# Two-layer trunk: S5 scan and retention, windowed attention, and MLPs

A Trainium2 kernel in Tile, and a series of changes to it. Each change is traced through the code, then its result is given.

The kernel runs an even layer (an S5 state-space scan beside retention), an odd attention layer and an MLP after each, on 256 tokens of width 2048. Every GEMM takes its 512 by 512 weight chunks in the order of `worder`; `wload` brings each in by sync DMA and splits it into float32r `whi` and `wlo`, and `mm3` adds three products in a PSUM bank. Side work is registered with `at(tick, phase, fn)` and traced by `pre`, `mid` and `post` as phases 0, 1 and 2 of a tick, each list in the order of registration. The S5 steps fill `self.G` unit by unit, `s5_scan` runs the recurrence in place, and `stage` copies from it for the output products. Engines are ordered by dependencies taken from the accesses in traced order, and tiles of one tag share a fixed number of slots.

## The inputs

The reference program's inputs, by name, type and shape:

~~~text
x: float32 [1, 256, 2048]
ln_g: float32 [2, 2, 2048]
ln_b: float32 [2, 2, 2048]
mlp_w1: float32 [2, 2048, 8192]
mlp_w2: float32 [2, 8192, 2048]
even_w_in: float32 [1, 2048, 5120]
even_w_out: float32 [1, 2048, 2048]
s5_lambda_re: float32 [1, 2, 64, 64]
s5_lambda_im: float32 [1, 2, 64, 64]
s5_log_step: float32 [1, 2, 64]
s5_b_re: float32 [1, 2, 64, 64, 16]
s5_b_im: float32 [1, 2, 64, 64, 16]
s5_c_re: float32 [1, 2, 64, 16, 64]
s5_c_im: float32 [1, 2, 64, 16, 64]
s5_d: float32 [1, 64, 16]
s5_w_glu: float32 [1, 1024, 1024]
s5_b_glu: float32 [1, 1024]
ret_log_decay: float32 [1, 2, 4]
odd_w_in: float32 [1, 2048, 3072]
odd_w_out: float32 [1, 2048, 2048]
attn_sink: float32 [1, 16]
~~~

## The kernel

This version passes the check below. Parts that the changes do not touch are left out, as marked.

~~~python
import math
from contextlib import ExitStack
import numpy as np
import concourse.bass as bass
import concourse.bacc as bacc
import concourse.tile as tile
from concourse import mybir
from concourse.bass_utils import run_bass_kernel_spmd
F32 = mybir.dt.float32
F32R = mybir.dt.float32r
I32 = mybir.dt.int32
AF = mybir.ActivationFunctionType
ALU = mybir.AluOpType
AX = mybir.AxisListType
PSUM = bass.MemoryType.PSUM
DRAM = bass.MemoryType.DRAM
D = 2048
L = 256
FF = 8192
ALPHA = float(4.0 ** 0.25)
NG = FF // 1024
C_ID = 0
C_RC = 128
C_RS = C_RC + 256
C_DF = C_RS + 256
C_OC = C_DF + 512
C_OS = C_OC + 32
C_BAND = C_OS + 32
C_D16 = C_BAND + 512
C_END = C_D16 + 16
MAGIC = 12582912.0
# ... lines 32 to 38 left out
def unit(d, q):
    return q // 4 * 32 + d * 16 + q % 4 * 4
class Trunk:
    def __init__(self, tc, I, out):
        self.tc = tc
        self.nc = tc.nc
        self.I = I
        self.out = out
    def ps(self):
        return self.pp.tile([128, 512], F32, name="ps", tag="ps")
    def tt(self, o, a, b, op):
        self.nc.vector.tensor_tensor(o, a, b, op=op)
    def mul(self, o, a, b):
        self.tt(o, a, b, ALU.mult)
    def add(self, o, a, b):
        self.tt(o, a, b, ALU.add)
    def sub(self, o, a, b):
        self.tt(o, a, b, ALU.subtract)
    def ts(self, o, a, s1, op0, s2=None, op1=None):
        if s2 is None:
            self.nc.vector.tensor_scalar(o, a, s1, None, op0=op0)
        else:
            self.nc.vector.tensor_scalar(o, a, s1, s2, op0=op0, op1=op1)
    def stt(self, o, a, s, b, op0, op1):
        self.nc.vector.scalar_tensor_tensor(o, a, s, b, op0=op0, op1=op1)
    def split(self, hi, lo, src):
        self.nc.scalar.copy(hi, src)
        self.sub(lo, src, hi.bitcast(F32))
    def rsqrt(self, out, v, eps, w):
        ve = self.sm.tile([128, w], F32, name="rs_ve", tag="rs_ve")
        self.ts(ve, v, eps, ALU.add)
        self.nc.gpsimd.tensor_tensor(out, ve, self.mhalf[:, 0:w], op=ALU.pow)
    def load(self, dst, src):
        with self.tc.issue_after(self.last):
            self.nc.sync.dma_start(dst, src)
    def weight_order(self):
        r4, r2 = range(4), range(2)
# ... lines 76 to 79 left out
        for l in r2:
# ... lines 81 to 83 left out
            for g in range(NG + 1):
                if g < NG:
                    o += [("mlp_w1", l, n, kc) for n in (2 * g, 2 * g + 1) for kc in r4]
                if g > 0:
                    o += [("mlp_w2", l, 2 * g - 2 + kc, n) for n in r4 for kc in r2]
        return o
    OA, B0, B1, B2 = 3, 16, 22, 32
    LG, KL, LB, AH, LP = 4, 3, 3, 3, 5
    S4, AS, AT, AO = 6, 0, 6, 8
    IN0, SCAN, OUT0 = 7, 28, 17
    TD, VD, WD, KN, LM, LO, TO, SY, LY, BB = 3, 6, 7, 7, 9, 16, 17, 19, 21, 14
    ODD_OUT = [(0, 0), (0, 1), (0, 2), (1, 0), (1, 1), (1, 2), (0, 3), (1, 3), (2, 0), (2, 1), (2, 2), (2, 3)]
    def weights(self, name, *idx):
        while len(self.wready) <= self.ahead and self.wnext < len(self.worder):
            nm, *ix = self.worder[self.wnext]
            self.wnext += 1
            src = self.I[nm]
            for i in ix:
                src = src[i]
            self.wready.append(((nm, *ix), self.wload(src)))
        key, (ws, self.after) = self.wready.pop(0)
        assert key == (name, *idx), (key, name, idx)
        return ws
    def wload(self, src):
        nc = self.nc
        raw = self.wp.tile([128, 4, 512], F32, name="wraw", tag="wraw")
        for part in ((slice(0, 2), slice(2, 4)) if self.wnext == 1 else (slice(0, 4),)):
            self.last = nc.sync.dma_start(raw[:, part], src[:, part]).ins
        res = []
        for b in range(2):
            pool = self.wpools[self.wcount % len(self.wpools)]
            self.wcount += 1
            hi = pool.tile([128, 2, 512], F32R, name="whi", tag="whi")
            lo = pool.tile([128, 2, 512], F32R, name="wlo", tag="wlo")
            src = raw[:, 2 * b:2 * b + 2, :]
            c = nc.scalar.copy(hi, src).ins
            d = nc.vector.tensor_tensor(lo, src, hi.bitcast(F32), op=ALU.subtract).ins
            res += [(hi[:, 0, :], lo[:, 0, :]), (hi[:, 1, :], lo[:, 1, :])]
        return res, (c, d)
    def mm3(self, o, a, b, first, last):
        nc = self.nc
        (ah, al), (bh, bl) = a, b
        nc.tensor.matmul(o, lhsT=ah, rhs=bh, start=first, stop=False)
        nc.tensor.matmul(o, lhsT=ah, rhs=bl, start=False, stop=False)
        nc.tensor.matmul(o, lhsT=al, rhs=bh, start=False, stop=last)
    def at(self, tick, phase, fn):
        self.plan.setdefault((tick, phase), []).append(fn)
    def run_phase(self, phase):
        with ExitStack() as st:
            for k in range(2):
                if self.OA >> k & 1 and self.after:
                    st.enter_context(self.tc.issue_after(self.after[k]))
            for fn in self.plan.pop((self.t, phase), ()):
                fn()
    def pre(self):
        self.t += 1
        self.run_phase(0)
    def mid(self):
        self.run_phase(1)
    def post(self):
        self.run_phase(2)
    def gemm_n(self, lhs, seq, nk, wsrc, evac):
        pss, done = {}, {}
        for n, kc in seq:
            ws = self.weights(*wsrc(n, kc))
            self.pre()
            if n not in pss:
                pss[n], done[n] = [self.ps(), self.ps()], 0
            for kk in range(4):
                if kk == 2:
                    self.mid()
                for m in range(2):
                    self.mm3(pss[n][m], lhs(kc * 4 + kk, m), ws[kk],
                             done[n] == 0 and kk == 0, done[n] == nk - 1 and kk == 3)
            done[n] += 1
            self.post()
# ... lines 160 to 162 left out
    def gemm_ms(self, lhs, ns, nk, wsrc, evac):
        ws = {}
        for m in range(2):
            for n in ns:
                ps = self.ps()
                for kc in range(nk):
                    if m == 0:
                        ws[n, kc] = self.weights(*wsrc(n, kc))
                    self.pre()
                    for kk in range(4):
                        if kk == 2:
                            self.mid()
                        self.mm3(ps, lhs(kc * 4 + kk, m), ws[n, kc][kk],
                                 kc == 0 and kk == 0, kc == nk - 1 and kk == 3)
                    self.post()
# ... lines 178 to 200 left out
    def new_xT(self):
        self.xh = [self.gp.tile([128, 8, 256], F32R, name="xh", tag="s8") for _ in range(2)]
        self.xl = [self.gp.tile([128, 8, 256], F32R, name="xl", tag="s8") for _ in range(2)]
    def xT_chunk(self, src, m, c):
        ps = self.ps()
        for j in range(4):
            self.nc.tensor.transpose(ps[:, j * 128:(j + 1) * 128], src[:, j * 128:(j + 1) * 128], self.ident)
        ps = ps.rearrange("p (a b) -> p a b", a=4)
        k0 = (c % 2) * 4
        t = slice(m * 128, m * 128 + 128)
        self.split(self.xh[c // 2][:, k0:k0 + 4, t], self.xl[c // 2][:, k0:k0 + 4, t], ps)
    def x_lhs(self, k, m):
        t = slice(m * 128, m * 128 + 128)
        return self.xh[k // 8][:, k % 8, t], self.xl[k // 8][:, k % 8, t]
    def x_rhs(self, k):
        return self.xh[k // 8][:, k % 8, :], self.xl[k // 8][:, k % 8, :]
    def ln_params(self, pool, tags, l, i, final=False):
        def rows():
            self.lng = pool.tile([128, D], F32, name="lng", tag=tags[0])
            self.load(self.lng, self.I["ln_g"][l, i].partition_broadcast(128))
            self.lnb = pool.tile([128, D], F32, name="lnb", tag=tags[1])
            self.load(self.lnb, self.I["ln_b"][l, i].partition_broadcast(128))
        self.ln_rows = rows
        if final:
            rows()
            return
        self.lnT = self.sm.tile([128, 2, 16], F32, name="lnT", tag="lnT")
        self.load(self.lnT, self.I["ln_T"][l, i])
    def ln_stats(self, m, c):
        if c == 0:
            self.st[m] = self.sm.tile([128, 4, 6], F32, name="st", tag="st")
        self.nc.vector.bn_stats(self.st[m][:, c, :], self.acc[:, m, c * 512:(c + 1) * 512])
    def ln_chunk(self, m, c, mv, rstd):
# ... lines 234 to 238 left out
        v = self.scr[0].tile([128, 4, 128], F32, name="lnv", tag=self.scr[1])
# ... lines 240 to 246 left out
    def ln_gain(self, m, c):
        cs = slice(c * 512, (c + 1) * 512)
        a = self.acc[:, m, cs]
        self.mul(a, a, self.lng[:, cs])
        self.add(a, a, self.lnb[:, cs])
    def ln_apply(self, m, final=False, later=0):
        nc = self.nc
        mv = self.sm.tile([128, 2], F32, name="mv", tag="mv")
        nc.vector.bn_aggr(mv, self.st[m].rearrange("p a b -> p (a b)"))
        rstd = self.sm.tile([128, 1], F32, name="rstd", tag="rstd")
# ... lines 257 to 271 left out
    def evac_acc(self, m, n, ps, alpha):
        a = self.acc[:, m, n * 512:(n + 1) * 512]
        if alpha:
            self.stt(a, a, ALPHA, ps, ALU.mult, ALU.add)
        else:
            self.add(a, ps, a)
    def mlp(self, l, hp, final):
        nc = self.nc
        def up(g):
            hh = hp.tile([128, 8, 256], F32R, name="hh", tag="hh")
            hl = hp.tile([128, 8, 256], F32R, name="hl", tag="hl")
            def sq(ps):
                r = hp.tile([128, 512], F32, name="r", tag="r")
                s = hp.tile([128, 512], F32, name="s", tag="s")
                nc.scalar.activation(r, ps, AF.Relu)
                nc.gpsimd.tensor_tensor(s, r, r, op=ALU.mult)
                return s
            def evac_t(n, t, ps):
                s = sq(ps.rearrange("p a b -> p (a b)")).rearrange("p (a b) -> p a b", a=2)
                f = (n % 2) * 4 + t * 2
                self.split(hh[:, f:f + 2, :], hl[:, f:f + 2, :], s)
            def evac_n(n, m, ps):
                s = sq(ps)
                def tr():
                    pt = self.ps()
                    for i in range(4):
                        nc.tensor.transpose(pt[:, i * 128:(i + 1) * 128], s[:, i * 128:(i + 1) * 128], self.ident)
                    t = slice(m * 128, m * 128 + 128)
                    self.split(hh[:, 0:4, t], hl[:, 0:4, t], pt.rearrange("p (a b) -> p a b", a=4))
                self.at(self.t + 2, 0, tr)
# ... lines 302 to 311 left out
            def lhs(k, m):
                t = slice(m * 128, m * 128 + 128)
                return hh[:, k, t], hl[:, k, t]
            def evac(n, m, ps):
                self.evac_acc(m, n, ps, g == 0)
                if last:
                    self.ln_stats(m, n)
                    if n == 3:
                        self.ln_apply(m, final, self.LG)
# ... lines 321 to 326 left out
        for g in range(NG):
            H = up(g)
# ... lines 329 to 335 left out
    def s5_tmp(self, nm):
        i = ("ex_x", "ex_n", "ex_r", "ex_q", "ex_s", "step", "y", "em1", "mag", "th").index(nm)
        if self.tmps[i // 4] is None:
            self.tmps[i // 4] = self.ep.tile([128, 4, 64], F32, name="tmps", tag="s1")
        return self.tmps[i // 4][:, i % 4, :]
    def s5_expm1(self, x, out_e=None, out_m1=None):
        t = self.s5_tmp
        xc, n, r, q, s = t("ex_x"), t("ex_n"), t("ex_r"), t("ex_q"), t("ex_s")
# ... lines 344 to 358 left out
    def cmul(self, o, x, y, t):
        (o_r, o_i), (x_r, x_i), (y_r, y_i) = o, x, y
        self.mul(t[0], x_r, y_r)
        self.mul(t[1], x_i, y_i)
        self.sub(o_r, t[0], t[1])
        self.mul(t[0], x_r, y_i)
        self.mul(t[1], x_i, y_r)
        self.add(o_i, t[0], t[1])
    def s5_params(self):
# ... lines 368 to 370 left out
        lam = ep.tile([128, 3, 64], F32, name="lam", tag="s1")
# ... lines 372 to 403 left out
        self.pw = ep.tile([128, 3, 9, 64], F32, name="pw", tag="pw")
# ... lines 405 to 417 left out
        self.z = ep.tile([128, 2, 64], F32, name="z", tag="s1")
# ... lines 419 to 427 left out
        for base, lo, cnt in ((1, 2, 1), (2, 3, 2), (4, 5, 4)):
            tt = [ep.tile([128, cnt, 64], F32, name=f"pwt{i}", tag="s1") for i in range(2)]
# ... lines 430 to 433 left out
        self.a8 = ep.tile([128, 2, 2, 64], F32, name="a8", tag="a8")
        nc.scalar.copy(self.a8[:, 0, 0, :], pw[:, 0, 8, :])
        nc.scalar.copy(self.a8[:, 1, 1, :], pw[:, 0, 8, :])
        nc.scalar.copy(self.a8[:, 0, 1, :], pw[:, 1, 8, :])
        nc.scalar.mul(self.a8[:, 1, 0, :], pw[:, 1, 8, :], -1.0)
        self.add(pw[:, 2], pw[:, 0], pw[:, 1])
        self.sub(pw[:, 1], pw[:, 1], pw[:, 0])
        yield
    def s5_bbar(self):
        b = self.b_in
        self.bb = bb = self.gp.tile([128, 2, 64, 16], F32, name="bb", tag="s8")
        for h in range(4):
            cs = slice(16 * h, 16 * h + 16)
            tt = [self.ep.tile([128, 16, 16], F32, name=f"bbt{i}", tag="s2") for i in range(2)]
            z = tuple(self.z[:, r, cs].unsqueeze(2).to_broadcast([128, 16, 16]) for r in range(2))
            self.cmul((bb[:, 0, cs], bb[:, 1, cs]), (b[:, 0, cs], b[:, 1, cs]), z, tt)
            yield
    def s5_pow(self, r, c0, k0, rev):
        a = self.pw[:, r, k0:k0 + 8, c0:c0 + 4]
        if rev:
            a = a[:, ::-1, :]
        return a.rearrange("p k q -> p q k").unsqueeze(3).to_broadcast([128, 4, 8, 16])
    def s5_prod(self, o, x, c0, k0, rev, conj):
        ep = self.ep
        sm = self.sm.tile([128, 4, 16], F32, name="xs", tag="xs", bufs=1)
        self.add(sm, x[:, 0], x[:, 1])
        t = [ep.tile([128, 4, 8, 16], F32, name=f"xt{i}", tag="s2") for i in range(2)]
        xb = [a.unsqueeze(2).to_broadcast([128, 4, 8, 16]) for a in (x[:, 0], x[:, 1], sm)]
        re, dif, tot = (self.s5_pow(r, c0, k0, rev) for r in range(3))
        f = lambda a: a.rearrange("p a b c -> p (a b c)")
        o0, o1 = (o[:, r].rearrange("p a b -> p (a b)") for r in range(2))
# ... lines 465 to 469 left out
        if conj:
            self.stt(o1, o1, -1.0, f(t[1]), ALU.mult, ALU.subtract)
        else:
            self.add(o1, o1, f(t[1]))
    def s5_in(self, d, q, tick, vtick):
        nc, ep = self.nc, self.ep
        c0 = unit(d, q)
        st = {}
        def make():
            st["F"] = Fm = ep.tile([128, 2, 4, 128], F32, name="Fm", tag="s4")
            self.s5_prod(Fm, self.bb[:, :, c0:c0 + 4], c0, 1, d == 0, False)
        def trans():
            st["T"] = FT = ep.tile([128, 8, 128], F32, name="FT", tag="s4")
            for r in range(2):
                ps = self.ps()
                for i in range(4):
                    nc.tensor.transpose(ps[:, i * 128:(i + 1) * 128], st["F"][:, r, i, :], self.ident)
                nc.scalar.copy(FT[:, r * 4:r * 4 + 4, :], ps.rearrange("p (a b) -> p a b", a=4))
        def state():
            ps = self.ps()
            V = ps[:, 0:256].rearrange("p (r h n) -> p r h n", r=2, h=2)
            FT = st["T"].rearrange("p (r i) x -> p r i x", r=2)
            for h in range(2):
                for i in range(4):
                    nc.tensor.matmul(V[32 * i:32 * i + 32, :, h, :],
                                     lhsT=self.U[:, (q * 4 + i) * 2 + h, :],
                                     rhs=FT[:, :, i, h * 64:(h + 1) * 64], start=True, stop=True)
            st["V"] = Vs = ep.tile([128, 2, 2, 64], F32, name="Vs", tag="s1")
            nc.scalar.copy(Vs.rearrange("p r h n -> p (r h n)"), ps[:, 0:256])
        def turn():
            ps = self.ps()
            for r in range(2):
                nc.tensor.transpose(ps[:, r * 128:(r + 1) * 128], st["V"][:, r].rearrange("p h n -> p (h n)"), self.ident)
            src = ps[:, 0:256].rearrange("p (r i j) -> p r i j", r=2, i=4)
            if d == 1:
                src = src[:, :, :, ::-1]
            nc.scalar.copy(self.G[:, :, c0:c0 + 4, :], src)
        self.at(tick, 0, make)
        self.at(tick + self.TD // 3, self.TD % 3, trans)
        self.at(tick + self.VD // 3, self.VD % 3, state)
        self.at(tick + self.WD // 3, self.WD % 3, turn)
    def s5_scan(self, half, j0, j1):
        ep = self.ep
        ps = slice(32 * half, 32 * half + 32)
        a8 = self.a8[:, :, :, ps]
        G = self.G[:, :, ps, :]
        for j in range(j0, j1):
            t = ep.tile([128, 2, 2, 32], F32, name="sc1", tag="sc1")
            p = G[:, :, :, j - 1].unsqueeze(2).to_broadcast([128, 2, 2, 32])
            self.mul(t, p, a8)
            for x in range(2):
                self.add(G[:, :, :, j], G[:, :, :, j], t[:, x])
    def s5_out(self, q, tick):
        nc, ep = self.nc, self.ep
        st = {"E": [None, None], "c": [None, None]}
        def load_c(d):
            st["c"][d] = c = ep.tile([128, 2, 4, 16], F32, name="c", tag="s1")
            self.load(c, self.I["s5_c"][:, :, unit(d, q):unit(d, q) + 4])
        def make(d):
            c0 = unit(d, q)
            st["E"][d] = Em = ep.tile([128, 2, 4, 128], F32, name="Em", tag="s4")
            self.s5_prod(Em, st["c"][d], c0, 0, d == 1, True)
        def stage(d):
            c0 = unit(d, q)
            S = self.stg[d]
            for h in range(2):
                hs = slice(h * 64, (h + 1) * 64)
                kb = (0 if d == 0 else 64) + 16 * h
                nc.scalar.copy(S[hs, :, :, kb:kb + 16], self.bb[hs, :, c0:c0 + 4])
                yb = (32 if d == 0 else 0) + 32 * h
                if d == 0:
                    nc.scalar.copy(S[hs, :, :, yb + 1:yb + 32], self.G[hs, :, c0:c0 + 4, 0:31])
                else:
                    nc.scalar.copy(S[hs, :, :, yb:yb + 31], self.G[hs, :, c0:c0 + 4, 30::-1])
        def mm(d):
            if d == 0:
                st["YK"] = self.ps()
            YK, S = st["YK"], self.stg[d]
            for i in range(4):
                for r in range(2):
                    w = 128 if d == 0 and r == 0 else 96
                    nc.tensor.matmul(YK[:, i * 128 + 32 * d:i * 128 + 32 * d + w],
                                     lhsT=st["E"][d][:, r, i, :], rhs=S[:, r, i, 0:w],
                                     start=(d == 0 and i == 0 and r == 0),
                                     stop=(d == 1 and i == 3 and r == 1))
            if d == 1:
                YK = YK.rearrange("p (i x) -> p i x", i=4)
                st["KT"] = KT = ep.tile([128, 2, 4, 32], F32, name="KT", tag="s1")
                for e in range(2):
                    nc.scalar.copy(KT[:, e], YK[:, :, 96 * e:96 * e + 32])
                st["y1"] = y1 = ep.tile([128, 4, 64], F32, name="y1", tag="s1")
                nc.scalar.copy(y1, YK[:, :, 32:96])
        def kern():
            kt = self.ps()
            for d in range(2):
                nc.tensor.transpose(kt[:, d * 128:(d + 1) * 128],
                                    st["KT"][:, d].rearrange("p a b -> p (a b)"), self.ident)
            kc = ep.tile([128, 240], F32, name="kc", tag="s1")
            nc.scalar.copy(kc[:, 0:128], kt[:, 128:256])
            nc.scalar.copy(kc[:, 128:240], kt[:, 16:128])
            mid = kc[:, 112:128]
            self.add(mid, kt[:, 0:16], mid)
            self.stt(mid, self.d16, self.s5d[:, q:q + 1], mid, ALU.mult, ALU.add)
            st["kd"] = kd = self.dp.tile([128, 240], F32, name="kd", tag="kd", bufs=3)
            nc.gpsimd.dma_start(kd, kc)
        def load_m():
            st["M"] = Mt = ep.tile([128, 8, 128], F32, name="Mt", tag="s4")
            kv = st["kd"].rearrange("(g c) x -> c g x", g=8)
            for s in range(8):
                nc.gpsimd.dma_start(Mt[16 * s:16 * s + 16], kv[:, :, (7 - s) * 16:(7 - s) * 16 + 128])
        def local():
            yl = self.ps()
            for g in range(8):
                a, i = g // 4, g % 4
                nc.tensor.matmul(yl[32 * i:32 * i + 32, a * 128:(a + 1) * 128], lhsT=self.U[:, q * 8 + g, :],
                                 rhs=st["M"][:, g, :], start=True, stop=True)
            st["yl"] = ys = ep.tile([128, 256], F32, name="ys", tag="s1")
            nc.scalar.copy(ys, yl[:, 0:256])
        def total():
            yl = self.ps()
            for a in range(2):
                nc.tensor.transpose(yl[:, a * 128:(a + 1) * 128], st["yl"][:, a * 128:(a + 1) * 128], self.ident)
            yv = ep.tile([128, 256], F32, name="yv", tag="s1")
            self.add(yv, yl[:, 0:256], st["y1"].rearrange("p a b -> p (a b)"))
            nc.scalar.activation(yv, yv, AF.Gelu_apprx_tanh)
            st["yv"] = yv
        def store_y():
            yv = st["yv"]
            st["yd"] = yd = self.dp.tile([128, 256], F32, name="yd", tag="yd", bufs=3)
            ydv = yd.rearrange("(g c) (t j) -> t c g j", g=8, t=8)
            for t in range(8):
                nc.sync.dma_start(ydv[t], yv[16 * t:16 * t + 16].rearrange("p (g j) -> p g j", g=8))
        def load_y():
            if q == 0:
                self.yg = self.gp.tile([128, 8, 256], F32, name="yg", tag="s8")
            nc.gpsimd.dma_start(self.yg[:, q, :], st["yd"])
        for d in range(2):
            self.at(tick + d - 1, 0, lambda d=d: load_c(d))
            self.at(tick + d, 0, lambda d=d: (make(d), stage(d)))
            self.at(tick + d, 2, lambda d=d: mm(d))
        for d, fn in ((self.KN, kern), (self.LM, load_m), (self.LO, local), (self.TO, total), (self.SY, store_y), (self.LY, load_y)):
            self.at(tick + d // 3, d % 3, fn)
    def s5_load_u(self, half):
        nc = self.nc
        if half == 0:
            self.U = self.gp.tile([128, 64, 32], F32, name="U", tag="s8")
        uv = self.u_dr[half].rearrange("(g c) (s j) -> s c g j", c=16, s=8)
        for s in range(8):
            nc.sync.dma_start(self.U[16 * s:16 * s + 16, 32 * half:32 * half + 32, :], uv[s])
    def s5_plan(self, t0):
        nc, ep = self.nc, self.ep
        def start():
            self.G = self.gp.tile([128, 2, 64, 32], F32, name="G", tag="s16")
            self.stg = []
            for d in range(2):
                S = ep.tile([128, 2, 4, 128 - 32 * d], F32, name=f"stg{d}", tag=f"stg{d}")
                nc.gpsimd.memset(S, 0.0)
                self.stg.append(S)
        self.at(t0, 0, start)
        i = 0
        for half in range(2):
            for d in range(2):
                for q in range(4 * half, 4 * half + 4):
                    self.s5_in(d, q, t0 + i, t0 + i + 1)
                    i += 1
        for half in range(2):
            a = t0 + 8 * half + self.SCAN // 3
            for k in range(8):
                self.at(a + k, self.SCAN % 3, lambda half=half, k=k: self.s5_scan(half, max(1, 4 * k), 4 * k + 4))
        e0 = t0 + self.OUT0
        for q in range(8):
            self.s5_out(q, e0 + 2 * q)
    def glu_in(self, c):
        if c == 0:
            self.yh = self.gp.tile([128, 8, 256], F32R, name="yh", tag="s8")
            self.yl = self.gp.tile([128, 8, 256], F32R, name="yl", tag="s8")
        cs = slice(2 * c, 2 * c + 2)
        self.split(self.yh[:, cs, :], self.yl[:, cs, :], self.yg[:, cs, :])
    def glu(self):
        nc, ep, gp = self.nc, self.ep, self.gp
        self.sh = gp.tile([128, 8, 256], F32R, name="sh", tag="s8")
        self.sl = gp.tile([128, 8, 256], F32R, name="sl", tag="s8")
        def evac(n, t, ps):
            f = n * 4 + t * 2
            sg = ep.tile([128, 2, 256], F32, name="sg", tag="s2")
            p = ep.tile([128, 2, 256], F32, name="sp", tag="s2")
            for i in range(2):
                nc.scalar.activation(sg[:, i, :], ps[:, i, :], AF.Sigmoid, bias=self.bglu[:, f + i:f + i + 1])
                self.mul(p[:, i, :].rearrange("p (j t) -> p t j", t=8),
                         sg[:, i, :].rearrange("p (t j) -> p t j", t=8),
                         self.yg[:, f + i, :].rearrange("p (t j) -> p t j", t=8))
            self.split(self.sh[:, f:f + 2, :], self.sl[:, f:f + 2, :], p)
        for n in range(2):
            self.gemm_t(lambda k: (self.yh[:, k, :], self.yl[:, k, :]), n, 2,
                        lambda n, kc: ("w_glu", n, kc), evac)
    def ret_rot(self, ps, m, dst, scale):
# ... lines 666 to 669 left out
        t1 = ep.tile([128, 512], F32, name="rt1", tag="s2")
        t2 = ep.tile([128, 512], F32, name="rt2", tag="s2")
# ... lines 672 to 674 left out
        o = ep.tile([128, 512], F32, name="ro", tag="s2")
        self.sub(v(o)[:, :, 0, :], v(t1)[:, :, 0, :], v(t2)[:, :, 1, :])
        self.add(v(o)[:, :, 1, :], v(t1)[:, :, 1, :], v(t2)[:, :, 0, :])
        def tr():
            pt = self.ps()
            for i in range(4):
                nc.tensor.transpose(pt[:, i * 128:(i + 1) * 128], o[:, i * 128:(i + 1) * 128], self.ident)
            nc.scalar.mul(dst[:, :, m * 128:(m + 1) * 128], pt.rearrange("p (a b) -> p a b", a=4), scale)
        self.at(self.t + 1, 1 + m, tr)
    def ret_scores(self, hp, h, st):
# ... lines 685 to 687 left out
        dt = ep.tile([128, 512], F32, name="dt", tag="s2")
        d2 = ep.tile([128, 512], F32, name="d2", tag="s2")
# ... lines 690 to 694 left out
        for jt in range(2):
            for x in range(2):
                nc.tensor.matmul(ps[:, jt, :], lhsT=kT[:, 2 * h + x, jt * 128:(jt + 1) * 128],
                                 rhs=qT[:, 2 * h + x, :], start=(x == 0), stop=(x == 1))
        st["P", h] = P = ep.tile([128, 2, 256], F32, name="P", tag="s2")
        self.mul(P, ps, dt.rearrange("p (a b) -> p a b", a=2))
    def ret_out(self, h, st):
# ... lines 702 to 704 left out
        for m in range(2):
            for jt in range(2):
                nc.tensor.matmul(o[:, m, :], lhsT=P[:, jt, m * 128:(m + 1) * 128],
                                 rhs=v[:, jt, h * 256:(h + 1) * 256], start=(jt == 0), stop=(jt == 1))
        mv = self.sm.tile([128, 2, 2], F32, name="hmv", tag="hmv")
        for m in range(2):
            s6 = self.sm.tile([128, 6], F32, name="hst", tag="hst")
            nc.vector.bn_stats(s6, o[:, m, :])
            nc.vector.bn_aggr(mv[:, m, :], s6)
        rstd = self.sm.tile([128, 2], F32, name="hrstd", tag="hrstd")
# ... lines 715 to 719 left out
    def ret_T(self, m, st):
        ps = self.ps()
        for i in range(4):
            self.nc.tensor.transpose(ps[:, i * 128:(i + 1) * 128], st["r"][:, m, i * 128:(i + 1) * 128], self.ident)
        t = slice(m * 128, m * 128 + 128)
        self.split(st["T"][:, 0, :, t], st["T"][:, 1, :, t], ps.rearrange("p (a b) -> p a b", a=4))
    def even(self):
        nc, I, at = self.nc, self.I, self.at
        with ExitStack() as st:
            ep = self.ep = Slab(st.enter_context(self.tc.tile_pool(name="even", bufs=1)),
                                {"s4": 9, "s2": 7, "s1": 8, "sc1": 2})
            dp = self.dp = st.enter_context(self.tc.tile_pool(name="evdram", bufs=1, space=DRAM))
            self.tmps = [None] * 3
            cst = I["cst"]
            small = {}
            self.new_xT()
            xs = {}
            def load_x(c):
                xs[c] = x = ep.tile([128, 2, 512], F32, name="x0", tag="s4")
                src = I["x"][:, c * 512:(c + 1) * 512].rearrange("(m p) f -> p m f", m=2)
                for m in ((slice(0, 1), slice(1, 2)) if c == 0 else (slice(0, 2),)):
                    self.last = nc.sync.dma_start(x[:, m], src[:, m]).ins
            def trans_x(c):
                for m in range(2):
                    self.xT_chunk(xs[c][:, m, :], m, c)
            def load_small():
                for nm, sz, src in (("s5d", 8, I["s5_d"]), ("bglu", 8, I["b_glu"]),
# ... lines 747 to 750 left out
                    small[nm] = ep.tile([128, sz], F32, name=nm, tag=nm)
# ... lines 752 to 754 left out
                lneg = ep.tile([128, 8], F32, name="lneg", tag="lneg")
# ... lines 756 to 758 left out
                self.lneg = lneg
            load_x(0)
            trans_x(0)
            for c in range(1, 4):
                at(c - 1, 0, lambda c=c: load_x(c))
                at(c - 1, 2, lambda c=c: trans_x(c))
            par = self.s5_params()
            for i in range(6):
                at(i, 1, lambda: next(par, None))
            def load_b():
                self.b_in = self.gp.tile([128, 2, 64, 16], F32, name="b", tag="s8")
                self.load(self.b_in, I["s5_b"])
            at(self.LB, 0, load_b)
            at(3, 0, load_small)
            bbar = self.s5_bbar()
            at(self.BB // 3, self.BB % 3, lambda: [None for _ in par])
            for h in range(4):
                d = (self.B0, self.B1, self.B2, self.B2 + 12)[h]
                at(d // 3, d % 3, lambda: next(bbar))
            self.u_dr = [dp.tile([512, 256], F32, name=f"u_dr{i}", tag=f"u_dr{i}") for i in range(2)]
            def evac_u(n, t, ps):
                u = ep.tile([128, 2, 8, 32], F32, name="u", tag="s2")
                for i in range(2):
                    nc.scalar.copy(u[:, i], ps[:, i, :].rearrange("p (j s) -> p s j", s=8))
                nc.gpsimd.dma_start(self.u_dr[n][t * 256:t * 256 + 256].rearrange("(i p) x -> p i x", i=2),
                                   u.rearrange("p i s j -> p i (s j)"))
            for half in range(2):
                at(4 + 4 * half, 0, lambda half=half: self.s5_load_u(half))
            self.s5_plan(self.IN0)
            for n in range(2):
                self.gemm_t(self.x_rhs, n, 4, lambda n, kc: ("even_w_in", n, kc), evac_u)
            rs = []
            for hp in range(2):
                R = {}
                rs.append(R)
                R["q"] = ep.tile([128, 4, 256], F32, name="qT", tag="s4")
                R["k"] = ep.tile([128, 4, 256], F32, name="kT", tag="s4")
                R["v"] = ep.tile([128, 2, 512], F32, name="v", tag="s4")
                R["g"] = ep.tile([128, 2, 512], F32, name="gt", tag="s4")
                evs = [lambda n, m, ps, R=R: self.ret_rot(ps, m, R["q"], 1.0),
                       lambda n, m, ps, R=R: self.ret_rot(ps, m, R["k"], 1.0 / 16.0),
                       lambda n, m, ps, R=R: nc.scalar.copy(R["v"][:, m, :], ps),
                       lambda n, m, ps, R=R: nc.scalar.activation(R["g"][:, m, :], ps, AF.Silu)]
                t = 8 + 16 * hp
                def alloc(R=R):
                    R["r"] = ep.tile([128, 2, 512], F32, name="rt", tag="s4")
                    R["T"] = self.gp.tile([128, 2, 4, 256], F32R, name="rr", tag="s8")
# ... lines 806 to 815 left out
            def load_xr():
                for m in range(2):
                    x = self.gp.tile([128, D], F32, name="xr", tag="s8")
                    self.load(x, I["x"][m * 128:(m + 1) * 128, :])
                    xr.append(x)
            at(self.t + 1, 0, load_xr)
            def r_lhs(k, m):
                t = slice(m * 128, m * 128 + 128)
                T = rs[k // 4 - 2]["T"]
                return T[:, 0, k % 4, t], T[:, 1, k % 4, t]
            def evac(n, m, ps):
                a = xr[m][:, n * 512:(n + 1) * 512]
                self.stt(a, a, ALPHA, ps, ALU.mult, ALU.add)
            for c in range(4):
                at(max(self.t + 4 + c, 45 + c), 2, lambda c=c: self.glu_in(c))
            self.gemm_n(r_lhs, [(n, kc) for a in (0, 2) for kc in (2, 3) for n in (a, a + 1)], 2,
                        lambda n, kc: ("even_w_out", n, kc), evac)
            while self.plan:
                self.pre()
                self.mid()
# ... lines 836 to 838 left out
    def even_out(self, xr, hp):
        self.acc = self.gp.tile([128, 2, D], F32, name="acc", tag="s16")
        self.ln_params(hp, ("hh", "hl"), 0, 0)
        self.new_xT()
        def lhs(k, m):
            t = slice(m * 128, m * 128 + 128)
            return self.sh[:, k, t], self.sl[:, k, t]
        def evac(n, m, ps):
            cs = slice(n * 512, (n + 1) * 512)
            self.add(self.acc[:, m, cs], ps, xr[m][:, cs])
            self.ln_stats(m, n)
            if n == 3:
                self.ln_apply(m)
# ... lines 852 to 854 left out
    def odd_rot(self, ps, m, o):
# ... lines 856 to 858 left out
        t1 = ep.tile([128, 4, 32], F32, name="ot1", tag="s05")
        t2 = ep.tile([128, 4, 32], F32, name="ot2", tag="s05")
# ... lines 861 to 868 left out
    def odd_T(self, ps, m, dst, later=0):
        ep = self.ep
        o = ep.tile([128, 4, 128], F32, name="oro", tag="s2")
        self.odd_rot(ps, m, o)
        def tr():
            pt = self.ps()
            for i in range(4):
                self.nc.tensor.transpose(pt[:, i * 128:(i + 1) * 128], o[:, i, :], self.ident)
            t = slice(m * 128, m * 128 + 128)
            self.split(dst[0][:, :, t], dst[1][:, :, t], pt.rearrange("p (a b) -> p a b", a=4))
        self.at(self.t + 1 + later, m, tr)
    def odd_att(self, g, m, qT, kT, v, om, tick):
# ... lines 881 to 883 left out
        def scores():
            st["s"] = sc = ep.tile([128, 4, 256], F32, name="sc", tag="s4")
# ... lines 886 to 891 left out
            nm = sm.tile([128, 4], F32, name="nm", tag="nm")
# ... lines 893 to 895 left out
            es = sm.tile([128, 4], F32, name="es", tag="es")
            self.sub(es, sk, nm)
            self.ts(nm, nm, -1.0, ALU.mult)
            den = sm.tile([128, 4], F32, name="den", tag="den")
# ... lines 900 to 906 left out
        def trans():
            st["p"] = pT = [ep.tile([128, 2, 512], F32R, name=f"pT{i}", tag="s4") for i in range(2)]
            for jt in range(2):
                ps = self.ps()
                for i in range(4):
                    nc.tensor.transpose(ps[:, i * 128:(i + 1) * 128], st["s"][:, i, jt * 128:(jt + 1) * 128], self.ident)
                self.split(pT[0][:, jt, :], pT[1][:, jt, :], ps)
        def outp():
            ps = self.ps()
            for jt in range(2):
                self.mm3(ps, [x[:, jt, g * 128:(g + 1) * 128] for x in v], [x[:, jt, :] for x in st["p"]],
                         jt == 0, jt == 1)
            self.split(om[:, 0, :, ms], om[:, 1, :, ms], ps.rearrange("p (a b) -> p a b", a=4))
        for d, fn in ((self.AS, scores), (self.AT, trans), (self.AO, outp)):
            self.at(tick + d // 3, d % 3, fn)
    def odd(self):
        nc, I = self.nc, self.I
        mix = []
        with ExitStack() as st:
            ep = self.ep = Slab(st.enter_context(self.tc.tile_pool(name="odd", bufs=1)),
                                {"s4": self.S4, "s2": 3, "s05": 4})
            self.scr = (ep, "s2")
            kT = [ep.tile([128, 4, 256], F32R, name=f"kT{i}", tag=f"kT{i}") for i in range(2)]
            src = lambda n, kc: ("odd_w_in", n, kc)
            def consts():
                oc = ep.tile([128, 64], F32, name="oc", tag="oc")
                self.load(oc, I["cst"][:, C_OC:C_OC + 64])
                self.oc = oc.rearrange("p (a b c) -> p a b c", a=2, b=2)
                self.band = ep.tile([128, 2, 256], F32, name="band", tag="band")
                self.load(self.band.rearrange("p a b -> p (a b)"), I["cst"][:, C_BAND:C_BAND + 512])
                self.sink = ep.tile([128, 16], F32, name="sink", tag="sink")
                self.load(self.sink, I["attn_sink"].partition_broadcast(128))
# ... lines 939 to 941 left out
            v = self.gp.tile([128, 2, 2, 512], F32R, name="v", tag="s8")
            v = [v[:, 0], v[:, 1]]
            self.gemm_n(self.x_lhs, k4(5), 4, src, lambda n, m, ps: self.split(v[0][:, m, :], v[1][:, m, :], ps))
            for g in range(4):
                qT = [ep.tile([128, 4, 256], F32R, name=f"qT{i}", tag="s4") for i in range(2)]
# ... lines 947 to 949 left out
                def alloc(om=om):
                    om[0] = self.gp.tile([128, 2, 4, 256], F32R, name="om", tag="s8")
# ... lines 952 to 957 left out
        def lhs(k, m):
            t = slice(m * 128, m * 128 + 128)
            om = mix[k // 4][0]
            return om[:, 0, k % 4, t], om[:, 1, k % 4, t]
        def evac(n, m, ps):
            self.evac_acc(m, n, ps, True)
            self.ln_stats(m, n)
            if n == 3:
                self.ln_apply(m)
# ... lines 967 to 973 left out
    def run(self):
# ... lines 975 to 980 left out
        with ExitStack() as st:
            e = st.enter_context
            cp = e(tc.tile_pool(name="const", bufs=1))
            self.sm = e(tc.tile_pool(name="small", bufs=2))
            self.wp = e(tc.tile_pool(name="wraw", bufs=2))
            wa = e(tc.tile_pool(name="wa", bufs=4))
            self.wpools = [wa]
            self.wcount = 0
            self.gp = Slab(e(tc.tile_pool(name="glob", bufs=1)), {"s8": 8, "s16": 1})
            self.pp = e(tc.tile_pool(name="pp", bufs=8, space=PSUM))
            self.ident = cp.tile([128, 128], F32, name="ident")
            nc.sync.dma_start(self.ident, self.I["cst"][:, C_ID:C_ID + 128])
            self.mhalf = cp.tile([128, 2], F32, name="mhalf")
            nc.vector.memset(self.mhalf, -0.5)
            xr = self.even()
            self.wpools.append(e(tc.tile_pool(name="wb", bufs=4)))
            self.ahead = self.AH
            with tc.tile_pool(name="mlp0", bufs=2) as hp:
# ... lines 999 to 1002 left out
            with tc.tile_pool(name="mlp1", bufs=2) as hp:
# ... lines 1004 to 1006 left out
class Slab:
    def __init__(self, pool, bufs):
        self.pool, self.bufs = pool, bufs
    def tile(self, shape, dtype, name, tag, bufs=None):
        return self.pool.tile(shape, dtype, name=name, tag=tag, bufs=bufs or self.bufs.get(tag, 1))
def const_table():
# ... lines 1013 to 1015 left out
    pos = np.arange(L, dtype=f)
    def cs(half, theta):
        inv = (f(1.0) / (f(theta) ** (np.arange(half, dtype=f) / f(half)))).astype(f)
        ang = (pos[:, None] * inv[None, :]).astype(f)
        return np.cos(ang).astype(f), np.sin(ang).astype(f)
    def lay(a):
        return a.reshape(2, 128, -1).transpose(1, 0, 2).reshape(128, -1)
# ... lines 1023 to 1033 left out
    cst[:, C_D16:C_D16 + 16] = np.tile(np.eye(16, dtype=f), (8, 1))
    return cst
def chunks(w):
    K, N = w.shape
    return np.ascontiguousarray(w.reshape(K // 512, 4, 128, N // 512, 512).transpose(3, 0, 2, 1, 4))
def lay_out(a):
    def gp(v):
        r = v.reshape(2, 2, 16, 2, 64, *v.shape[3:])
        r = np.moveaxis(r, (3, 4, 1), (0, 1, 2))
        return r.reshape(128, 64, *v.shape[3:])
# ... lines 1044 to 1068 left out
def kernel(**inputs):
    arrays = lay_out({k: np.asarray(v) for k, v in inputs.items()})
    nc = bacc.Bacc("TRN2", target_bir_lowering=False, num_devices=1)
    I = {k: nc.dram_tensor(f"in_{k}_dram", v.shape, mybir.dt.from_np(v.dtype), kind="ExternalInput").ap()
         for k, v in arrays.items()}
    out = nc.dram_tensor("out_0_dram", (L, D), F32, kind="ExternalOutput").ap()
    with tile.TileContext(nc) as tc:
        Trunk(tc, I, out).run()
    r = run_bass_kernel_spmd(nc, [{f"in_{k}_dram": v for k, v in arrays.items()}], core_ids=[0])
    return r.results[0]["out_0_dram"].reshape(1, L, D)
~~~

## The check

Each version is built for the chip and then run in the instruction-level simulator with its race detector on. The run must end, and the outputs must be finite and agree with the reference within bounds. A version can fail by a data race (a PSUM bank conflict among them), a semaphore race, a deadlock, NaN or inf, wrong values, a read of memory that it has not written, or a refusal by the build. The simulator fills memory that was never written with NaN and refuses most reads of bytes that still belong to an earlier tile. Tile gives a tile its slot at its first write; tiles of one tag take their slots in the order in which the code first writes them, while other ready work may be reordered; a deadlock over slots is found when the kernel is built.

## Change 1, to the kernel above

This one passes the check and is taken as given; some later changes start from it.

~~~diff
--- before.py
+++ after.py
@@ -107,8 +107,7 @@
     def wload(self, src):
         nc = self.nc
         raw = self.wp.tile([128, 4, 512], F32, name="wraw", tag="wraw")
-        for part in ((slice(0, 2), slice(2, 4)) if self.wnext == 1 else (slice(0, 4),)):
-            self.last = nc.sync.dma_start(raw[:, part], src[:, part]).ins
+        self.last = nc.sync.dma_start(raw, src).ins
         res = []
         for b in range(2):
             pool = self.wpools[self.wcount % len(self.wpools)]
@@ -736,9 +735,8 @@
             xs = {}
             def load_x(c):
                 xs[c] = x = ep.tile([128, 2, 512], F32, name="x0", tag="s4")
-                src = I["x"][:, c * 512:(c + 1) * 512].rearrange("(m p) f -> p m f", m=2)
-                for m in ((slice(0, 1), slice(1, 2)) if c == 0 else (slice(0, 2),)):
-                    self.last = nc.sync.dma_start(x[:, m], src[:, m]).ins
+                self.last = nc.sync.dma_start(
+                    x, I["x"][:, c * 512:(c + 1) * 512].rearrange("(m p) f -> p m f", m=2)).ins
             def trans_x(c):
                 for m in range(2):
                     self.xT_chunk(xs[c][:, m, :], m, c)
~~~

## Change 2, on top of change 1

~~~diff
--- before.py
+++ after.py
@@ -87,6 +87,7 @@
                 if g > 0:
                     o += [("mlp_w2", l, 2 * g - 2 + kc, n) for n in r4 for kc in r2]
         return o
+    P0, LS = 1, 3
     OA, B0, B1, B2 = 3, 16, 22, 32
     LG, KL, LB, AH, LP = 4, 3, 3, 3, 5
     S4, AS, AT, AO = 6, 0, 6, 8
@@ -107,7 +108,8 @@
     def wload(self, src):
         nc = self.nc
         raw = self.wp.tile([128, 4, 512], F32, name="wraw", tag="wraw")
-        self.last = nc.sync.dma_start(raw, src).ins
+        for part in ((slice(0, 2), slice(2, 4)) if self.wnext == 1 else (slice(0, 4),)):
+            self.last = nc.sync.dma_start(raw[:, part], src[:, part]).ins
         res = []
         for b in range(2):
             pool = self.wpools[self.wcount % len(self.wpools)]
@@ -506,7 +508,6 @@
         self.at(tick, 0, make)
         self.at(tick + self.TD // 3, self.TD % 3, trans)
         self.at(tick + self.VD // 3, self.VD % 3, state)
-        self.at(tick + self.WD // 3, self.WD % 3, turn)
     def s5_scan(self, half, j0, j1):
         ep = self.ep
         ps = slice(32 * half, 32 * half + 32)
@@ -579,15 +580,8 @@
         def local():
             yl = self.ps()
             for g in range(8):
-                a, i = g // 4, g % 4
-                nc.tensor.matmul(yl[32 * i:32 * i + 32, a * 128:(a + 1) * 128], lhsT=self.U[:, q * 8 + g, :],
-                                 rhs=st["M"][:, g, :], start=True, stop=True)
-            st["yl"] = ys = ep.tile([128, 256], F32, name="ys", tag="s1")
-            nc.scalar.copy(ys, yl[:, 0:256])
-        def total():
-            yl = self.ps()
-            for a in range(2):
-                nc.tensor.transpose(yl[:, a * 128:(a + 1) * 128], st["yl"][:, a * 128:(a + 1) * 128], self.ident)
+                nc.tensor.matmul(yl[:, g * 32:(g + 1) * 32], lhsT=st["M"][:, g, :], rhs=self.U[:, q * 8 + g, :],
+                                 start=True, stop=True)
             yv = ep.tile([128, 256], F32, name="yv", tag="s1")
             self.add(yv, yl[:, 0:256], st["y1"].rearrange("p a b -> p (a b)"))
             nc.scalar.activation(yv, yv, AF.Gelu_apprx_tanh)
@@ -606,7 +600,7 @@
             self.at(tick + d - 1, 0, lambda d=d: load_c(d))
             self.at(tick + d, 0, lambda d=d: (make(d), stage(d)))
             self.at(tick + d, 2, lambda d=d: mm(d))
-        for d, fn in ((self.KN, kern), (self.LM, load_m), (self.LO, local), (self.TO, total), (self.SY, store_y), (self.LY, load_y)):
+        for d, fn in ((self.KN, kern), (self.LM, load_m), (self.LO, local), (self.SY, store_y), (self.LY, load_y)):
             self.at(tick + d // 3, d % 3, fn)
     def s5_load_u(self, half):
         nc = self.nc
@@ -762,12 +756,13 @@
                 at(c - 1, 2, lambda c=c: trans_x(c))
             par = self.s5_params()
             for i in range(6):
-                at(i, 1, lambda: next(par, None))
+                d = self.P0 + 3 * i
+                at(d // 3, d % 3, lambda: next(par, None))
             def load_b():
                 self.b_in = self.gp.tile([128, 2, 64, 16], F32, name="b", tag="s8")
                 self.load(self.b_in, I["s5_b"])
             at(self.LB, 0, load_b)
-            at(3, 0, load_small)
+            at(self.LS, 0, load_small)
             bbar = self.s5_bbar()
             at(self.BB // 3, self.BB % 3, lambda: [None for _ in par])
             for h in range(4):
~~~

The change restores the split first weight load, names two plan offsets, takes `turn` out of the plan, and lets `local` form its product untransposed in place of `total`. Two things are to be checked: whether the new columns of `yl` match the layout of `st["y1"]` and `store_y`, and whether every part of `self.G` that `s5_scan` and `stage` read has been written by then.

Each matmul of `local` now has `st["M"][:, g, :]` as `lhsT` and 32 columns of `self.U` as `rhs`. The Trainium skill's page "TensorE: Matmul & The Clock Gate" gives the product as `lhsT.T @ rhs`, so group `g` fills columns 32g to 32g + 31 on 128 partitions. `y1` takes `YK[:, :, 32:96]`, where half `h` of lane `i` starts at 32h, so its flat column is (2i + h)·32 + j. The matching index of `self.U` is `(q * 4 + i) * 2 + h`, that is 8q + g with g = 2i + h. `store_y` splits the 256 columns with `g=8`, so the layouts agree.

`self.G` is allocated by `start` without a fill. Only `turn` and the adds of `s5_scan` have it as a destination, and no `at` names `turn` any more. The first scan stands at t0 + 28 // 3 = t0 + 9, phase 1; the first `stage` comes at t0 + 17. With `j` = 1, `self.mul(t, p, a8)` reads column 0 of 32 units. The adds write only columns 1 to 31, so column 0 has no writer, and this multiply reads memory that was never written.

Verdict: it reads memory that it has not written, or goes out of bounds.

Result: the version read memory that it had not written, or went out of bounds.

~~~text
RuntimeError: Attempt to read data for sbuf tensor G_744 (id: 88) accessed memory that's uninitialized
~~~

## Change 3, on top of change 1

~~~diff
--- before.py
+++ after.py
@@ -91,7 +91,7 @@
     LG, KL, LB, AH, LP = 4, 3, 3, 3, 5
     S4, AS, AT, AO = 6, 0, 6, 8
     IN0, SCAN, OUT0 = 7, 28, 17
-    TD, VD, WD, KN, LM, LO, TO, SY, LY, BB = 3, 6, 7, 7, 9, 16, 17, 19, 21, 14
+    TD, VD, WD, KN, LM, LO, TO, SY, LY, BB = 3, 6, 7, 7, 9, 15, 16, 18, 21, 14
     ODD_OUT = [(0, 0), (0, 1), (0, 2), (1, 0), (1, 1), (1, 2), (0, 3), (1, 3), (2, 0), (2, 1), (2, 2), (2, 3)]
     def weights(self, name, *idx):
         while len(self.wready) <= self.ahead and self.wnext < len(self.worder):
@@ -506,7 +506,6 @@
         self.at(tick, 0, make)
         self.at(tick + self.TD // 3, self.TD % 3, trans)
         self.at(tick + self.VD // 3, self.VD % 3, state)
-        self.at(tick + self.WD // 3, self.WD % 3, turn)
     def s5_scan(self, half, j0, j1):
         ep = self.ep
         ps = slice(32 * half, 32 * half + 32)
~~~

The change plans `local`, `total` and `store_y` one phase earlier and removes the line that plans `turn`. Two things are to be checked: whether `st["M"]`, `st["yl"]` and `st["yv"]` are each produced before the step that reads them at the new offsets, and whether every element of `self.G` that `s5_scan` and `stage` read is written beforehand.

In a call of `s5_out`, `load_m` has offset 9, which is phase 0 of tick + 3. `LO` = 15 puts `local` at tick + 5, phase 0; `TO` = 16 puts `total` at tick + 5, phase 1; and `SY` = 18 puts `store_y` at tick + 6, phase 0. So `st["M"]` is set two ticks before `local`, `st["yl"]` one phase before `total`, and `st["yv"]` two phases before `store_y`. `st["y1"]` comes from `mm(1)` at tick + 1, also before `total`.

`start` allocates `self.G` and does not fill it; its `memset` goes to the `stg` tiles. `state` ends in `Vs`; the step that carries it on into `self.G[:, :, c0:c0 + 4, :]` is `turn`, which is still defined but registered nowhere. The remaining writers are the adds of `s5_scan`, whose `j` runs from 1 to 31. The scan of half 0 begins at t0 + 9, phase 1, eight ticks ahead of the first `stage`. Its first instruction is `self.mul(t, p, a8)` with `p` from `G[:, :, :, j - 1]`, column 0 of all 32 units. Nothing has ever written that column, so the multiply reads uninitialised memory.

Verdict: it reads memory that it has not written, or goes out of bounds.

Result: the version read memory that it had not written, or went out of bounds.

~~~text
RuntimeError: Attempt to read data for sbuf tensor G_743 (id: 88) accessed memory that's uninitialized
~~~

## Change 4, to the kernel above

~~~diff
--- before.py
+++ after.py
@@ -90,8 +90,8 @@
     OA, B0, B1, B2 = 3, 16, 22, 32
     LG, KL, LB, AH, LP = 4, 3, 3, 3, 5
     S4, AS, AT, AO = 6, 0, 6, 8
-    IN0, SCAN, OUT0 = 7, 28, 17
-    TD, VD, WD, KN, LM, LO, TO, SY, LY, BB = 3, 6, 7, 7, 9, 16, 17, 19, 21, 14
+    IN0, SCAN, OUT0 = 7, 9, 17
+    TD, VD, KN, LM, LO, SY, LY, BB = 3, 6, 7, 9, 16, 18, 21, 14
     ODD_OUT = [(0, 0), (0, 1), (0, 2), (1, 0), (1, 1), (1, 2), (0, 3), (1, 3), (2, 0), (2, 1), (2, 2), (2, 3)]
     def weights(self, name, *idx):
         while len(self.wready) <= self.ahead and self.wnext < len(self.worder):
@@ -107,8 +107,7 @@
     def wload(self, src):
         nc = self.nc
         raw = self.wp.tile([128, 4, 512], F32, name="wraw", tag="wraw")
-        for part in ((slice(0, 2), slice(2, 4)) if self.wnext == 1 else (slice(0, 4),)):
-            self.last = nc.sync.dma_start(raw[:, part], src[:, part]).ins
+        self.last = nc.sync.dma_start(raw, src).ins
         res = []
         for b in range(2):
             pool = self.wpools[self.wcount % len(self.wpools)]
@@ -486,28 +485,22 @@
                     nc.tensor.transpose(ps[:, i * 128:(i + 1) * 128], st["F"][:, r, i, :], self.ident)
                 nc.scalar.copy(FT[:, r * 4:r * 4 + 4, :], ps.rearrange("p (a b) -> p a b", a=4))
         def state():
-            ps = self.ps()
-            V = ps[:, 0:256].rearrange("p (r h n) -> p r h n", r=2, h=2)
-            FT = st["T"].rearrange("p (r i) x -> p r i x", r=2)
+            V = self.ps()
+            for r in range(2):
+                for i in range(4):
+                    g = (q * 4 + i) * 2
+                    j = r * 4 + i
+                    nc.tensor.matmul(V[:, j * 64:(j + 1) * 64], lhsT=st["T"][:, j, :],
+                                     rhs=self.U[:, g:g + 2, :].rearrange("p a b -> p (a b)"), start=True, stop=True)
+            V = V.rearrange("p (r i g j) -> p r i g j", r=2, i=4, g=2)
             for h in range(2):
-                for i in range(4):
-                    nc.tensor.matmul(V[32 * i:32 * i + 32, :, h, :],
-                                     lhsT=self.U[:, (q * 4 + i) * 2 + h, :],
-                                     rhs=FT[:, :, i, h * 64:(h + 1) * 64], start=True, stop=True)
-            st["V"] = Vs = ep.tile([128, 2, 2, 64], F32, name="Vs", tag="s1")
-            nc.scalar.copy(Vs.rearrange("p r h n -> p (r h n)"), ps[:, 0:256])
-        def turn():
-            ps = self.ps()
-            for r in range(2):
-                nc.tensor.transpose(ps[:, r * 128:(r + 1) * 128], st["V"][:, r].rearrange("p h n -> p (h n)"), self.ident)
-            src = ps[:, 0:256].rearrange("p (r i j) -> p r i j", r=2, i=4)
-            if d == 1:
-                src = src[:, :, :, ::-1]
-            nc.scalar.copy(self.G[:, :, c0:c0 + 4, :], src)
+                src = V[h * 64:(h + 1) * 64, :, :, h, :]
+                if d == 1:
+                    src = src[:, :, :, ::-1]
+                nc.scalar.copy(self.G[h * 64:(h + 1) * 64, :, c0:c0 + 4, :], src)
         self.at(tick, 0, make)
         self.at(tick + self.TD // 3, self.TD % 3, trans)
         self.at(tick + self.VD // 3, self.VD % 3, state)
-        self.at(tick + self.WD // 3, self.WD % 3, turn)
     def s5_scan(self, half, j0, j1):
         ep = self.ep
         ps = slice(32 * half, 32 * half + 32)
@@ -580,15 +573,8 @@
         def local():
             yl = self.ps()
             for g in range(8):
-                a, i = g // 4, g % 4
-                nc.tensor.matmul(yl[32 * i:32 * i + 32, a * 128:(a + 1) * 128], lhsT=self.U[:, q * 8 + g, :],
-                                 rhs=st["M"][:, g, :], start=True, stop=True)
-            st["yl"] = ys = ep.tile([128, 256], F32, name="ys", tag="s1")
-            nc.scalar.copy(ys, yl[:, 0:256])
-        def total():
-            yl = self.ps()
-            for a in range(2):
-                nc.tensor.transpose(yl[:, a * 128:(a + 1) * 128], st["yl"][:, a * 128:(a + 1) * 128], self.ident)
+                nc.tensor.matmul(yl[:, g * 32:(g + 1) * 32], lhsT=st["M"][:, g, :], rhs=self.U[:, q * 8 + g, :],
+                                 start=True, stop=True)
             yv = ep.tile([128, 256], F32, name="yv", tag="s1")
             self.add(yv, yl[:, 0:256], st["y1"].rearrange("p a b -> p (a b)"))
             nc.scalar.activation(yv, yv, AF.Gelu_apprx_tanh)
@@ -607,7 +593,7 @@
             self.at(tick + d - 1, 0, lambda d=d: load_c(d))
             self.at(tick + d, 0, lambda d=d: (make(d), stage(d)))
             self.at(tick + d, 2, lambda d=d: mm(d))
-        for d, fn in ((self.KN, kern), (self.LM, load_m), (self.LO, local), (self.TO, total), (self.SY, store_y), (self.LY, load_y)):
+        for d, fn in ((self.KN, kern), (self.LM, load_m), (self.LO, local), (self.SY, store_y), (self.LY, load_y)):
             self.at(tick + d // 3, d % 3, fn)
     def s5_load_u(self, half):
         nc = self.nc
@@ -633,9 +619,9 @@
                     self.s5_in(d, q, t0 + i, t0 + i + 1)
                     i += 1
         for half in range(2):
-            a = t0 + 8 * half + self.SCAN // 3
+            a = t0 + 8 * half + self.SCAN
             for k in range(8):
-                self.at(a + k, self.SCAN % 3, lambda half=half, k=k: self.s5_scan(half, max(1, 4 * k), 4 * k + 4))
+                self.at(a + k, 0, lambda half=half, k=k: self.s5_scan(half, max(1, 4 * k), 4 * k + 4))
         e0 = t0 + self.OUT0
         for q in range(8):
             self.s5_out(q, e0 + 2 * q)
~~~

The change merges the first weight load, has `state` write `self.G` directly without `turn`, folds `total` into `local`, and counts `SCAN` in whole ticks. Two things are to be checked: whether `V[h * 64:(h + 1) * 64, :, :, h, :]` holds the values that `turn` copied into `self.G`, and whether all of a half's `state` calls are traced before its first `s5_scan`.

For `j` = 4r + i, `state` multiplies `st["T"][:, j, :]` with two adjacent groups of `self.U`, so partition 64h + n holds both groups' sums for that row. `V[h * 64:(h + 1) * 64, :, :, h, :]` keeps the group whose index equals the partition half. That is the sum over `FT[:, :, i, h * 64:(h + 1) * 64]` that `turn` transposed to the same place, with the same reversal for `d == 1`. The eight products fill 512 columns, one bank. The Trainium skill's page "PSUM — Partial Sum Buffer" says a group's first matmul clears bits, not data, so finished columns survive.

With `VD` = 6, `state` of unit index `i` stands at t0 + i + 2, phase 0. Half 0 ends with `i` = 7 at t0 + 9 and half 1 with `i` = 15 at t0 + 17, exactly the first scan slots. `s5_plan` registers every `s5_in` before any scan, and `run_phase` keeps that order, so all 32 units precede the scan. `stage` for `q` = 0 and 4 comes at t0 + 17 and t0 + 25, after scans ending at t0 + 16 and t0 + 24. In `local`, column 32g + j with g = 2i + h is also that of `y1`; `local` at tick + 5, phase 1, sets `st["yv"]` before `store_y` at tick + 6, phase 0; and the merged load covers all of `raw`.

Verdict: it passes the check.

Result: the version passed the check.

## Change 5, on top of change 1

~~~diff
--- before.py
+++ after.py
@@ -90,8 +90,8 @@
     OA, B0, B1, B2 = 3, 16, 22, 32
     LG, KL, LB, AH, LP = 4, 3, 3, 3, 5
     S4, AS, AT, AO = 6, 0, 6, 8
-    IN0, SCAN, OUT0 = 7, 28, 17
-    TD, VD, WD, KN, LM, LO, TO, SY, LY, BB = 3, 6, 7, 7, 9, 16, 17, 19, 21, 14
+    IN0, SCAN, OUT0 = 7, 9, 17
+    TD, VD, WD, KN, LM, LO, TO, SY, LY, BB = 3, 6, 7, 7, 9, 15, 16, 18, 21, 14
     ODD_OUT = [(0, 0), (0, 1), (0, 2), (1, 0), (1, 1), (1, 2), (0, 3), (1, 3), (2, 0), (2, 1), (2, 2), (2, 3)]
     def weights(self, name, *idx):
         while len(self.wready) <= self.ahead and self.wnext < len(self.worder):
@@ -632,9 +632,9 @@
                     self.s5_in(d, q, t0 + i, t0 + i + 1)
                     i += 1
         for half in range(2):
-            a = t0 + 8 * half + self.SCAN // 3
+            a = t0 + 8 * half + self.SCAN
             for k in range(8):
-                self.at(a + k, self.SCAN % 3, lambda half=half, k=k: self.s5_scan(half, max(1, 4 * k), 4 * k + 4))
+                self.at(a + k, 0, lambda half=half, k=k: self.s5_scan(half, max(1, 4 * k), 4 * k + 4))
         e0 = t0 + self.OUT0
         for q in range(8):
             self.s5_out(q, e0 + 2 * q)
~~~

The change counts `SCAN` in whole ticks, plans `s5_scan` in phase 0, and moves `local`, `total` and `store_y` one phase earlier. Two things are to be checked: whether every `turn` of a half has written its columns of `self.G` before that half's `s5_scan` reads them, and whether `st["M"]`, `st["yl"]` and `st["yv"]` exist when `local`, `total` and `store_y` use them.

`turn` has offset `WD` = 7, so unit index `i` writes its four columns of units at t0 + i + 2, phase 1. Half 0 covers `i` = 0 to 7. Index 6 is traced at t0 + 8, phase 1, and index 7 at t0 + 9, phase 1. The scan of half 0 now starts at t0 + 9, phase 0, which `pre` traces before `mid` reaches phase 1. Index 7 is `d` = 1, `q` = 3, and `unit` gives 16 + 12 = 28. With `j` = 1, `self.mul(t, p, a8)` reads column 0 of units 0 to 31, of which only 0 to 27 have been written.

At the second place, `load_m` at tick + 3 precedes `local` at tick + 5, phase 0; `total` follows in phase 1 and `store_y` at tick + 6, phase 0, so each value exists when it is used. What decides is the multiply. The later write by `turn` is a write after that read, so dependency tracking keeps it behind, and units 28 to 31 of `self.G` are read before anything has filled them.

Verdict: it reads memory that it has not written, or goes out of bounds.

Result: the version read memory that it had not written, or went out of bounds.

~~~text
RuntimeError: Attempt to read data for sbuf tensor G_743 (id: 88) accessed memory that's partially uninitialized
~~~
